# A change to a kernel

A Trainium2 kernel in raw Bass. Each change is traced through the code before it is run; then its result is given, and at the end why.

## The inputs

From the reference program:

~~~python
D_MODEL = 1024
BATCH = 1
SEQ = 1024
DEPTH = 1
GDN_HEADS = 4
GDN_HEAD_DIM = 128
GDN_WIDTH = GDN_HEADS * GDN_HEAD_DIM
CONV_WIDTH = 4
CHUNK = 64
SWA_HEADS = 8
SWA_HEAD_DIM = 64
SWA_WIDTH = SWA_HEADS * SWA_HEAD_DIM
DILATED_PATTERNS = ((128, 1), (512, 4), (2048, 16))
NUM_BUCKETS = 32
MAX_DISTANCE = 2048
MIX_WIDTH = GDN_WIDTH + SWA_WIDTH
IN_SIZES = (GDN_WIDTH, GDN_WIDTH, GDN_WIDTH, GDN_WIDTH, GDN_HEADS, GDN_HEADS,
            SWA_WIDTH, SWA_WIDTH, SWA_WIDTH)
IN_COLS = sum(IN_SIZES)
D_FF = ((-(-8 * D_MODEL // 3)) + 255) // 256 * 256
RMS_EPS = 1e-6
DEPTH_2 = 2
GRID_W = 64
CTX_LEN = 256
HEAD_DIM = 64
RWKV_HEADS = 6
GQA_Q_HEADS = 6
GQA_KV_HEADS = 2
GQA_REP = GQA_Q_HEADS // GQA_KV_HEADS
NA_HEADS = 4
RWKV_W = RWKV_HEADS * HEAD_DIM
GQA_W = GQA_Q_HEADS * HEAD_DIM
GQA_KV_W = GQA_KV_HEADS * HEAD_DIM
NA_W = NA_HEADS * HEAD_DIM
D_MIX = RWKV_W + GQA_W + NA_W
DECAY_RANK = 32
ICLR_RANK = 32
D_IN = sum(_SPLIT_SIZES)
Q_BLOCK = 128
NA_WIN_ROWS = 8
def setup_inputs(seed=0):
    out = dict(first_inputs(seed))
    for name, value in second_inputs(seed + 1).items():
        if name != "x":
            out[name + "_2"] = value
    return out
def setup_inputs(seed=0):
    import zlib
    import numpy as np
    out = dict(_drawn_inputs(seed))
    spreads = {}
    factors = {'ctx_2': 8.0,
     'c_ctx_2': 5.988,
     'b_mod_2': 8.0,
     'decay_w2_2': 8.0,
     'iclr_a0_2': 3.223,
     'iclr_a2_2': 2.901,
     'rwkv_k_k_2': 28.338,
     'rwkv_k_a_2': 8.0,
     'rwkv_gn_g_2': 8.0,
     'rwkv_gn_b_2': 64.0,
     'gqa_q_norm_2': 8.0,
     'gqa_k_norm_2': 8.0,
     'na_rpb_2': 64.0,
     'ln_b_2': 4.155}
    for name, (base, spread) in spreads.items():
        noise = np.random.default_rng([zlib.crc32(name.encode()), seed]).standard_normal(out[name].shape)
        drawn = base * np.exp(spread * noise) if base else spread * noise
        out[name] = __import__('jax').numpy.asarray(drawn.astype(out[name].dtype))
    for name, factor in factors.items():
        out[name] = (out[name] * factor).astype(out[name].dtype)
    return out
~~~

## The kernel

This version passes the check below. Parts that the changes do not touch are left out, as marked.

~~~python
import numpy as np
from contextlib import ExitStack
import concourse.bass as bass
from concourse import mybir
F32 = mybir.dt.float32
ALU = mybir.AluOpType
ACT = mybir.ActivationFunctionType
AX_X = mybir.AxisListType.X
ds = bass.ds
P = 128
TOP = 53208
D = 1024
KT = D // P
SEQ = 1024
# ... lines 15 to 20 left out
FFT = FF // P
# ... lines 22 to 25 left out
GH, GN = 4, SEQ // P
# ... lines 27 to 58 left out
        same = (i[:, None] // (2 * s)) == (i[None, :] // (2 * s))
        lev.append(same & (i[:, None] // s % 2 == 1) & (i[None, :] // s % 2 == 0))
    halves = lambda m: np.concatenate([m[0:64, 0:64], m[64:P, 64:P]], 0).astype(np.float32)
# ... lines 62 to 80 left out
    def __init__(self, nc, ctx, name, start=0):
        self.sem = ctx.enter_context(nc.semaphore(name))
        self.planned = start
class Steps:
    def __init__(self, signal, names, iterations, by=1):
        names = names.split() if isinstance(names, str) else names
        self.sem, self.base, self.by = signal.sem, signal.planned, by
        self.index = {name: i for i, name in enumerate(names)}
        assert len(self.index) == len(names)
        signal.planned += by * len(names) * iterations
    def at(self, it, name):
        return it * (self.by * len(self.index)) + (self.base + self.by * (self.index[name] + 1))
    def last(self, it, name):
        return it * (self.by * len(self.index)) + (self.base + self.by * (self.index[name] + 1 - len(self.index)))
    def before(self, it, n):
        return it * (self.by * len(self.index)) + (self.base + self.by * n)
class Core:
    def __init__(self, nc, ctx, io):
        self.nc, self.io = nc, io
        self.arena = ctx.enter_context(nc.sbuf_tensor("arena", [P, TOP], F32))
        self.psum = ctx.enter_context(nc.psum_tensor("psum", [P, 8, 512], F32))
        self.pe = Signal(nc, ctx, "pe_step", CREDIT)
        self.act = Signal(nc, ctx, "act_step", CREDIT)
        self.dve = Signal(nc, ctx, "dve_step", CREDIT)
        self.pool = Signal(nc, ctx, "pool_step", CREDIT)
        self.stage_end = Signal(nc, ctx, "stage_end")
        self.w_in = [Signal(nc, ctx, f"weights_in{i}") for i in range(8)]
        self.unit_used = [0] * 8
        self.moved = [Signal(nc, ctx, f"moved{i}") for i in range(24)]
        self.stored = [Signal(nc, ctx, f"stored{i}") for i in range(4)]
        self.stages = []
        self.W = self.arena[:, 0:8192]
        self.C = self.arena[:, 8192:8192 + NCONST]
        self.free0 = 8192 + NCONST
    def const(self, name, n=None):
        a, w = CONST[name]
        if name == "levT64":
            return self.C[:, a + n * 64:a + (n + 1) * 64]
        if n is not None:
            return self.C[:, a + n * P:a + (n + 1) * P]
        return self.C[:, a:a + w]
# ... lines 122 to 131 left out
    def __init__(self, core, nc, ctx, name, bank0):
        self.nc, self.io, self.arena, self.W, self.C, self.free0 = nc, core.io, core.arena, core.W, core.C, core.free0
        self.psum = core.psum[:, bank0:8, :]
        self.pe = Signal(nc, ctx, name + "_pe_step", CREDIT)
        self.act = Signal(nc, ctx, name + "_act_step", CREDIT)
        self.dve = Signal(nc, ctx, name + "_dve_step", CREDIT)
        self.pool = Signal(nc, ctx, name + "_pool_step", CREDIT)
        self.stage_end = Signal(nc, ctx, name + "_stage_end")
        self.moved = [Signal(nc, ctx, f"{name}_moved{i}") for i in range(12)]
        self.stages = []
class Room:
    def __init__(self, *areas):
        self.areas = [list(a) for a in areas]
# ... lines 145 to 149 left out
class Stage:
    steps, gap = 0, 2
    def __init__(self, core):
        self.c = core
        self.beside, self.second = [], []
        core.stages.append(self)
        core.stage_end.planned += 4
        self.meet = core.stage_end.planned
    def pace(self, n):
# ... lines 159 to 171 left out
    def drive(self, program, meets):
        side, second = self.beside_steps(self.beside, program, meets), self.beside_steps(self.second, program, meets)
# ... lines 174 to 179 left out
        for _ in main or ():
            pass
        for _ in side:
            pass
        for _ in second:
# ... lines 185 to 198 left out
                stage.leave(meets)
# ... lines 200 to 207 stand in the diff
        rest = tiles[len(tiles) % 2:]
        self.units = [rest[i:i + 2] for i in range(0, len(rest), 2)]
# ... lines 210 to 216 left out
        self.S = {s: take(half, P) for s in ("S1", "S2", "S4")}
# ... lines 218 to 223 left out
        self.weights, self.landed, self.done = {}, {}, {}
        loads = ([("alone", 2)] if self.alone else []) + [(u, 2 * (u % 2) + i) for u in range(self.N) for i in range(2)]
        for u, chunk in loads:
            core.w_in[chunk].planned += 16
            self.weights[u, chunk % 2] = (core.w_in[chunk].sem, core.w_in[chunk].planned)
        def store(u, kind, rows):
            signal = self.sems[kind][u % 2 if kind == "21" else 0]
            self.done[u, kind] = (signal.sem, signal.planned)
            signal.planned += 16 * len(rows)
# ... lines 233 to 239 stand in the diff
                store(u, "x", [self.units[u][i][1] for i in self.early[u]])
# ... lines 241 to 254 left out
        self.s_pe, self.s_act, self.s_dve = Steps(core.pe, pe, 1), Steps(core.act, act, 1), Steps(core.dve, dve, 1)
# ... lines 256 to 258 left out
        self.steps, self.next_loads = (3 if self.alone else 0) + 8 * self.N, lambda sp: None
# ... lines 260 to 264 left out
    def chunk(self, i):
        return self.c.W[:, i * 1024:i * 1024 + 1024].rearrange("p (k f) -> p k f", k=KT)
# ... lines 267 to 277 left out
    def wait_stored(self, eng, row):
        for sem, value in self.landed[row]:
            eng.wait_ge(sem, value)
    def wait_room(self, eng, u, kind):
        sem, value = self.done[u, kind]
        if value:
            eng.wait_ge(sem, value)
    def sp(self, sp):
        E, A = self.s_pe, self.s_act
        def load(u, chunk, col):
            sp.dma_start(self.chunk(chunk), self.w[:, :, col:col + P]).then_inc(self.weights[u, chunk % 2][0], 16)
# ... lines 289 to 297 left out
        if self.alone:
            load("alone", 2, self.alone[0])
        for i in range(2):
# ... lines 301 to 307 stand in the diff
                        load(1, 2 + x, self.units[1][x][0])
                sp.wait_ge(A.sem, A.at(0, f"alone{i}"))
# ... lines 310 to 315 left out
        for u in range(self.N):
            for n in range(8):
# ... lines 318 to 329 left out
                if n == 7 and u + 2 < self.N:
                    sp.wait_ge(E.sem, E.at(0, f"P4_{u}"))
# ... lines 332 to 347 stand in the diff
                pe.wait_ge(*self.weights[u, i])
            if self.early[u]:
                if u:
                    pe.wait_ge(Dv.sem, Dv.at(0, f"u2_{u - 1}"))
                elif self.alone:
# ... lines 353 to 359 left out
            for p, b, left, right in self.ORDER:
                if u == 0 and self.alone and b < 3 and p in ("P1", "P5", "P6"):
                    pe.wait_ge(A.sem, A.at(0, f"alone{b}"))
# ... lines 363 to 382 left out
                L, R = self.left(u, left), self.B[right]
# ... lines 384 to 388 left out
    def apply(self, act, dst, src, row):
        kind = self.function(row)
        if kind == "eighth":
            return act.activation(dst, src, ACT.Copy, scale=0.125)
        return act.activation(dst, src, ACT.Silu) if kind else act.copy(dst, src)
# ... lines 394 to 400 stand in the diff
                act.copy(dst, ps[:, i, 0:n]).then_inc(A.sem, 1)
                yield
        for u, unit in enumerate(self.units):
# ... lines 404 to 409 left out
            for n in range(8):
# ... lines 411 to 416 left out
                if n == 1:
                    act.wait_ge(E.sem, E.at(0, f"P1_{u}"))
                    self.wait_room(act, u, "21")
                    act.copy(self.block(u, "21"), ps[:, 0, :]).then_inc(A.sem, 1)
# ... lines 421 to 430 left out
        ps, E, A, Dv, B = self.c.psum, self.s_pe, self.s_act, self.s_dve, self.B
# ... lines 432 to 441 left out
        def right_sum(t, x, y, after=None):
# ... lines 443 to 494 left out
        for _ in range(self.steps):
            yield
        for signal, value in self.end.items():
            pool.wait_ge(signal.sem, value)
class GatedPairs(Stage):
# ... lines 500 to 508 left out
        self.S = [{s: room.take(core, half, P) for s in ("S1", "S2", "S4")} for _ in range(2)]
# ... lines 510 to 519 left out
        self.s_pe, self.s_act, self.s_dve = Steps(core.pe, pe, 1), Steps(core.act, act, 1), Steps(core.dve, dve, 1)
# ... lines 521 to 525 left out
        core.unit_used[6] = core.unit_used[7] = 0
        self.steps = 7 * self.N
# ... lines 528 to 539 left out
        E = self.s_pe
# ... lines 541 to 549 left out
    def run_pe(self, pe):
        E, A, Dv = self.s_pe, self.s_act, self.s_dve
        for u in range(self.N):
            self.wait_weights(pe, u)
            for p, b, left, right in self.ORDER:
# ... lines 555 to 569 left out
                L, R = self.left(u, left), self.B[right]
# ... lines 571 to 577 left out
        E, A, Dv = self.s_pe, self.s_act, self.s_dve
        ps = self.c.psum
# ... lines 580 to 596 left out
    def silu(self, act, u, i, j):
        act.wait_ge(self.s_dve.sem, self.s_dve.at(0, f"c{u}_{i + 1}{j + 1}"))
        act.activation(self.g[i][j], self.g[i][j], ACT.Silu).then_inc(self.s_act.sem, 1)
    def run_dve(self, dve):
        E, A, Dv, B = self.s_pe, self.s_act, self.s_dve, self.B
        def left_sums(u, first):
            L = lambda name: self.left(u, name)
# ... lines 604 to 655 left out
class TokenNorm(Stage):
    def __init__(self, core, room, src, n, g, dst):
        super().__init__(core)
        self.src, self.n, self.g, self.dst = src, n, g, dst
        self.rows, self.zs, self.st = room.take(core, n, D), room.take(core, 2, D), room.take(core, n, 2)
        self.sems = (core.w_in[4:8] + core.stored)[0:n]
        self.base = [s.planned for s in self.sems]
        for s in self.sems:
            s.planned += 16
        self.s_pe = Steps(core.pe, [f"t{t}_{h}" for t in range(n) for h in range(2)], 1)
# ... lines 666 to 673 stand in the diff
    def sp(self, sp):
        for t in range(self.n):
            sp.dma_start(self.rows[:, t, :], self.src[t * P:(t + 1) * P, :]).then_inc(self.sems[t].sem, 16)
# ... lines 677 to 683 stand in the diff
                for k in range(4):
                    ins = pe.transpose(self.c.psum[:, 2 * (t % 2) + h, k * P:(k + 1) * P],
                                       self.zs[:, t % 2, (4 * h + k) * P:(4 * h + k + 1) * P], self.c.const("ident"))
                ins.then_inc(E.sem, 1)
    def half(self, t, h):
        return [(k, self.dst[:, k, t * P:(t + 1) * P], self.c.psum[:, 2 * (t % 2) + h, k % 4 * P:(k % 4 + 1) * P])
                for k in range(4 * h, 4 * h + 4)]
    def run_act(self, act):
        E, A, Dv = self.s_pe, self.s_act, self.s_dve
        for i in range(self.n + 2):
# ... lines 694 to 699 stand in the diff
                    ins = act.activation(dst, src, ACT.Copy, scale=self.g(k))
                ins.then_inc(A.sem, 1)
    def run_dve(self, dve):
        E, A, Dv = self.s_pe, self.s_act, self.s_dve
        for i in range(self.n + 2):
            if i < self.n:
# ... lines 706 to 709 left out
                dve.tensor_tensor_reduce(self.zs[:, i % 2, :], x, x, 1.0, 0.0, ALU.mult, ALU.add, self.st[:, i, 0:1])
                dve.drain().then_inc(Dv.sem, 1)
            if 0 < i <= self.n:
# ... lines 713 to 720 stand in the diff
                    ins = dve.tensor_scalar(dst, src, self.g(k), None, ALU.mult)
                ins.then_inc(Dv.sem, 1)
class Tile:
    def __init__(self, src, dst, at=None, scale=None, shift=None, gate=None):
        self.src, self.dst, self.at, self.scale, self.shift, self.gate = src, dst, at, scale, shift, gate
class TokenPairs(Stage):
    def __init__(self, core, room, w, lhs, first, n, sums=None, spare=None, low=None, after=()):
        super().__init__(core)
        self.w, self.x, self.first, self.n, self.sums, self.after, self.rows = w, lhs, first, n, sums, after, None
        self.half, self.U = (w.shape[1] if sums else len(w)) // 2, 2 if sums else 1
        self.passes = n // (2 * self.U)
        last = 2 if sums else 3
# ... lines 733 to 737 left out
        self.parts = [(k, min(k + 4, self.half)) for k in range(0, self.half, 4)]
# ... lines 739 to 755 left out
        C = len(self.cuts)
# ... lines 757 to 759 left out
        for p in range(self.passes):
# ... lines 761 to 765 left out
            else:
                dve += left(3, p) + [f"u2_{p}_0", f"v_{p}_0"] + left(1, p + 1) + left(2, p + 1) + [f"c{p}_0_22", f"c{p}_0_12"]
                dve += left(4, p + 1) + [f"c{p}_0_21"]
        self.s_pe, self.s_act, self.s_dve = Steps(core.pe, pe, 1), Steps(core.act, act, 1), Steps(core.dve, dve, 1)
# ... lines 770 to 776 stand in the diff
        return (2 * p, 2 * p + 1) if self.U == 1 else (4 * p + j, 4 * p + 2 + j)
    def ready(self, t):
        p, j, b = (t // 2, 0, t % 2) if self.U == 1 else (t // 4, t % 2, t % 4 // 2)
        A, Dv = self.s_act, self.s_dve
# ... lines 781 to 791 left out
        i, row = {"A11": (0, a), "A12": (h, a), "A21": (0, b), "A22": (h, b), "S3": (0, b), "S4": (h, a)}[name]
# ... lines 793 to 808 left out
    def sp(self, sp):
        E, C = self.s_pe, len(self.cuts)
# ... lines 811 to 832 left out
    def run_pe(self, pe):
        E, A, Dv, C = self.s_pe, self.s_act, self.s_dve, len(self.cuts)
        J = range(self.U)
        for p in range(self.passes):
            for n, (x, b, left, right) in enumerate(self.ORDER):
                for c, (k0, k1) in enumerate(self.cuts):
                    if self.sums:
                        i = (7 * p + n) * C + c
                        pe.wait_ge(self.c.w_in[i % 8].sem, self.in_base[i % 8] + 16 * (i // 8 + 1))
                    elif p == 0 and right[0] == "B":
                        for k in range(4 * (right == "B21" or right == "B22"), 4 + 4 * (right == "B21" or right == "B22")):
                            pe.wait_ge(self.c.w_in[k].sem, self.in_base[k] + 16)
# ... lines 845 to 863 left out
                    R = self.right(right, 7 * p + n, c)
                    for k in range(k0, k1):
                        g = self.parts[k // 4]
                        for j in J:
                            ins = pe.matmul(self.bank(j, b), self.left(p, j, left, *g)[:, k - g[0], :], R[:, k - k0, :],
                                            start=(x in ("P1", "P5", "P6", "P7") and k == 0), stop=(k == self.half - 1),
# ... lines 870 to 875 stand in the diff
            for x, b, _, _ in self.ORDER:
                for c in range(C):
                    for j in range(self.U) if c == C - 1 else ():
                        if x == "P1":
                            act.wait_ge(E.sem, self.end("P1", p))
                            self.wait_room(act, p, j, 1)
                            act.copy(self.block(p, j, "21"), self.bank(j, 0)).then_inc(A.sem, 1)
                        if x == "P2":
                            act.wait_ge(E.sem, self.end("P2", p))
                            self.wait_room(act, p, j, 0)
                            act.copy(self.block(p, j, "11"), self.bank(j, 0)).then_inc(A.sem, 1)
                    yield
    def run_dve(self, dve):
        E, A, Dv, C = self.s_pe, self.s_act, self.s_dve, len(self.cuts)
# ... lines 890 to 912 left out
        def right_sum(t, x, y, chunks, after=None):
# ... lines 914 to 968 left out
    def __init__(self, lane, room, product, tiles, kind, rows, dst=None, again=False, extra=(), slots=2):
        super().__init__(lane)
        self.product, self.tiles, self.kind, self.dst, self.again, self.extra = product, tiles, kind, dst, again, extra
        self.row_src, self.slots = rows, slots
        n, take = len(tiles), lambda *shape: room.take(lane, *shape)
        product.rows, self.n = self, n
        self.x, self.z = take(2, D), take(2, D)
        self.sq = take(2, D) if again or kind == "ln" else None
        self.rows, self.st = {name: take(D) for name in rows}, take(2, 4)
        self.groups = [(t, t + 1) for t in range(0, n, 2)]
        self.work = {"rms": 6 if again else 4, "ln": 7}[kind]
        self.per = self.work + (2 if dst is not None else 0)
        self.lead = 2 if extra else 0
        self.steps = self.lead + self.per * len(self.groups)
# ... lines 983 to 994 left out
        turned = lambda ts: [f"t{t}_{h}" for t in ts for h in range(2)]
# ... lines 996 to 1009 left out
        self.s_pe, self.s_act, self.s_dve = Steps(lane.pe, pe, 1), Steps(lane.act, act, 1), Steps(lane.dve, dve, 1)
# ... lines 1011 to 1013 left out
        for sem, value in self.product.ready(t):
            eng.wait_ge(sem, value)
    def x_landed(self, t):
        before = sum(1 for e in range(len(self.extra)) if e == t % 2)
# ... lines 1018 to 1024 left out
        c, E, Dv = self.c, self.s_pe, self.s_dve
# ... lines 1026 to 1033 left out
        for _ in range(self.lead):
# ... lines 1035 to 1052 left out
        E, A, Dv, ident = self.s_pe, self.s_act, self.s_dve, self.c.const("ident")
# ... lines 1054 to 1081 left out
        at = self.tile(t).at
# ... lines 1083 to 1086 left out
        E, A, Dv = self.s_pe, self.s_act, self.s_dve
# ... lines 1088 to 1134 left out
        E, A, Dv = self.s_pe, self.s_act, self.s_dve
# ... lines 1136 to 1217 left out
class DownSums(Stage):
    def __init__(self, lane, buf, w, sums):
        super().__init__(lane)
        self.b, self.w, self.sums, self.half = buf, w, sums, FFT // 2
        self.base = [lane.moved[8 + i].planned for i in range(2)]
        lane.moved[8].planned += 32 * self.half
        lane.moved[9].planned += 64 * self.half
        self.s_dve = Steps(lane.dve, "t1 t3 t2 t4", self.half)
        self.steps = 5 * self.half
# ... lines 1227 to 1241 left out
    def run_dve(self, dve):
        Dv = self.s_dve
        B = lambda i, j: self.b[:, i - 1, 512 * (j - 1):512 * j]
# ... lines 1245 to 1257 left out
    def __init__(self, lane, room, cond, w, par, bias, ms, gates):
        super().__init__(lane)
        take = lambda *shape: room.take(lane, *shape)
        self.cond, self.w, self.par, self.ms, self.gates, self.bias_src = cond, w, par, ms, gates, bias
        self.sc, self.ring, self.acc = take(KT, 2), take(2, 4, 512), take(4, 512)
        self.bias, self.row = take(2, D)[0:1], take(2, 512)[0:1]
        self.pieces = [(l, i) for l in range(2) for i in range(6)]
        self.ring_base = [lane.moved[i].planned for i in range(2)]
        self.row_base = [lane.moved[2 + i].planned for i in range(2)]
        lane.moved[4].planned += 32
        self.bias_in = lane.moved[4].planned
        for l, i in self.pieces:
            for s in range(2):
                lane.moved[s].planned += 16
            for c in range(self.conds(l, i)) if i > 3 else ():
                lane.moved[2 + c].planned += 16
        self.row_end = [lane.moved[2 + i].planned for i in range(2)]
        self.steps = 4 * len(self.pieces) + 4
        self.names = [f"p{p}_{c}" for p, (l, i) in enumerate(self.pieces) for c in range(self.conds(l, i) if i > 3 else 1)]
        dve = []
        for step, done in enumerate(self.events()):
            dve += [f"h{step // 4}_{step % 4 // 2}"] if step % 2 and step // 4 < len(self.pieces) else []
            dve += [f"p{done[0]}_{done[1]}"] if done else []
        self.s_pe, self.s_dve = Steps(lane.pe, self.names, 1), Steps(lane.dve, dve, 1)
        self.s_act = Steps(lane.act, "silu", 1)
# ... lines 1283 to 1291 left out
        c, Dv = self.c, self.s_dve
# ... lines 1293 to 1314 left out
        ps, ones, Dv = self.c.psum[:, 0, :], self.c.const("ones"), self.s_dve
        last = None
# ... lines 1317 to 1336 left out
        ps, stores, E, Dv = self.c.psum[:, 0, :], [0, 0], self.s_pe, self.s_dve
        dve.wait_ge(self.s_act.sem, self.s_act.at(0, "silu"))
# ... lines 1339 to 1376 left out
class GdnPrep(Stage):
    def __init__(self, core, gemm, proj, cw, outs, buf):
        super().__init__(core)
        self.gemm, self.proj, self.cw, self.outs = gemm, proj, cw, outs
        n = SEQ + 3
        self.raw = [buf[:, i * 1028:i * 1028 + n] for i in range(3)]
        self.cv = [buf[:, 3084 + i * SEQ:3084 + (i + 1) * SEQ] for i in range(3)]
        self.sq = [buf[:, 6156 + i * SEQ:6156 + (i + 1) * SEQ] for i in range(2)]
        self.base = [core.moved[i].planned for i in range(3)]
        for i in range(3):
            core.moved[i].planned += 16 * GH
        self.s_pool = Steps(core.pool, "pads", 1)
        self.s_pe = Steps(core.pe, "sum0 sum1", GH)
        self.s_act = Steps(core.act, "silu0 sq0 silu1 sq1 silu2 std0 std1", GH)
        self.s_dve = Steps(core.dve, "conv0 conv1 conv2 out0 out1", GH)
        self.steps = 9 * GH
# ... lines 1393 to 1420 left out
    def run_act(self, act):
        A, E, Dv = self.s_act, self.s_pe, self.s_dve
        def silu(h, i):
# ... lines 1424 to 1446 left out
    def run_dve(self, dve):
        A, Dv = self.s_act, self.s_dve
# ... lines 1449 to 1469 left out
        dve.wait_ge(self.s_pool.sem, self.s_pool.at(0, "pads"))
# ... lines 1471 to 1483 left out
class GdnGates(Stage):
    def __init__(self, core, hT, w, par, beta, g, buf):
        super().__init__(core)
# ... lines 1487 to 1515 stand in the diff
        act.wait_ge(self.s_dve.sem, self.s_dve.at(0, "biased"))
        act.activation(self.t[2], self.t[1], ACT.Abs).then_inc(self.s_act.sem, 1)
        act.wait_ge(self.s_act.sem, self.s_act.at(0, "abs"))
        act.activation(self.t[2], self.t[2], ACT.Exp, scale=-1.0).then_inc(self.s_act.sem, 1)
        act.wait_ge(self.s_act.sem, self.s_act.at(0, "exp"))
        act.activation(self.t[3], self.t[2], ACT.Ln, bias=1.0).then_inc(self.s_act.sem, 1)
# ... lines 1522 to 1530 stand in the diff
        dve.tensor_scalar(self.t[4], self.t[1], 0.0, None, ALU.max).then_inc(self.s_dve.sem, 1)
        yield
        dve.wait_ge(self.s_act.sem, self.s_act.at(0, "ln"))
# ... lines 1534 to 1543 left out
class Gdn(Stage):
# ... lines 1545 to 1547 left out
        self.q, self.k, self.v, self.beta, self.g, self.out = q, k, v, beta, g, out
# ... lines 1549 to 1567 left out
        self.prod = [p for r in range(-1, self.RN + 1) for p in self.order(r)]
        self.place = {p: i for i, p in enumerate(self.prod)}
        self.on_act = {p: p[:2] in ("gr", "tA", "vt", "tD") or p[0] in "ywuzo" for p in self.prod}
        self.s_pe = Steps(core.pe, self.prod, 1)
# ... lines 1572 to 1578 left out
        self.s_act, self.s_dve, self.s_pool = Steps(core.act, act, 1), Steps(core.dve, dve, 1), Steps(core.pool, pool, 1)
    def order(self, r):
# ... lines 1581 to 1583 left out
        rest = lambda i: [f"kt{i}", f"vt{i}", f"tD{i}", f"kq{i}"] if inv else []
# ... lines 1585 to 1607 left out
        b, s, E, A, Dv = self.b, self.s_pool, self.s_pe, self.s_act, self.s_dve
# ... lines 1609 to 1659 left out
        b, s, A, Dv, O = self.b, self.s_pe, self.s_act, self.s_dve, self.s_pool
# ... lines 1661 to 1786 left out
    def run_act(self, act):
# ... lines 1788 to 1790 left out
        for r in range(-1, self.RN + 1):
            t, u = r % 2, (r + 1) % 2
            for name in self.order(r):
# ... lines 1794 to 1797 left out
                if p[:2] == "gr":
                    act.wait_ge(Dv.sem, Dv.at(0, f"dd{i}@{r}"))
                    D = b[f"D{i}{u}"]
# ... lines 1801 to 1908 left out
    def __init__(self, core, room, mix, gate_rows, onorm, gate):
        super().__init__(core)
        self.mix, self.gate_rows, self.onorm = mix, gate_rows, onorm
        self.gate, self.sq = gate, room.take(core, GH, SEQ)
        self.base = [core.moved[i].planned for i in range(2)]
        for i in range(2):
            core.moved[i].planned += 16 * (GH // 2)
        self.s_pe = Steps(core.pe, "sum", GH)
        self.s_act = Steps(core.act, [f"{x}{h}" for h in range(GH) for x in ("sq", "sum")] + [f"std{h}" for h in range(GH)], 1)
        self.s_dve = Steps(core.dve, "out", GH)
        self.steps = 2 * GH + 1 + 4 * GH
# ... lines 1920 to 2271 left out
    def __init__(self, core, rel, table, flat, band, buf):
        super().__init__(core)
        self.rel, self.table, self.flat, self.band = rel, table, flat, band
        self.r = buf[0:BUCKETS + 1, 0:BH]
        self.t = buf[0:BUCKETS + 1, 8:8 + GELEN]
        self.f = buf[0:BH, 8 + GELEN:8 + 2 * GELEN]
        self.base = core.moved[0].planned
        core.moved[0].planned += 16 * 4
        self.steps = 12
        self.s_pe = Steps(core.pe, "f", 1)
        self.s_act = Steps(core.act, "f", 1)
# ... lines 2283 to 2312 left out
    def __init__(self, core, pairs):
        super().__init__(core)
        self.pairs = pairs
        for i in range(len(pairs)):
            core.moved[i].planned += 16
        self.loaded = [core.moved[i].planned for i in range(len(pairs))]
# ... lines 2319 to 2324 left out
PARAM = {}
# ... lines 2326 to 2331 left out
RT = 3
SEGS = ((0, CTX), (CTX, TOK2))
NCH = TOK2 // P
# ... lines 2335 to 3007 left out
    def __init__(self, core, room, y, bonus, gate, mix, par):
        super().__init__(core)
        self.y, self.bonus, self.gate, self.mix, self.par = y, bonus, gate, mix, par
        self.a = [room.take(core, TOK2) for _ in range(2)]
        self.b2, self.bo, self.g, self.t = [room.take(core, TOK2) for _ in range(4)]
        self.m = self.b2
        self.base = [core.moved[i].planned for i in range(3)]
        for i, n in enumerate((1, NCH, 2)):
            core.moved[i].planned += 16 * n * RT
        self.s_pe = Steps(core.pe, "mean0 mean1 var0 var1", RT)
        self.s_act = Steps(core.act, "mean0 mean1 sq var0 var1 std", RT)
        self.s_dve = Steps(core.dve, "sum cen out", RT)
        self.steps = 16 * RT
# ... lines 3021 to 3114 left out
class GqaPrep(Stage):
    def __init__(self, core, gemm, proj, kx, vx, cos, sin, par, at):
        super().__init__(core)
        self.gemm, self.proj, self.kx, self.vx, self.par = gemm, proj, kx, vx, par
        R = core.region
        self.cos, self.sin = R(at, SEQ), R(at + SEQ, SEQ)
        self.cos_src, self.sin_src = cos, sin
        at += 2 * SEQ
        self.x, self.sq, self.rot = R(at, 2, TOK2), R(at + 2 * TOK2, 2, TOK2), R(at + 4 * TOK2, SEQ)
        self.base = [core.moved[8 + i].planned for i in range(2)]
        self.out = [core.moved[i].planned for i in range(2)]
        for j in range(4):
            core.moved[8 + j % 2].planned += 16
            core.moved[j % 2].planned += 16 if j < 3 else 96
        self.v_out = core.moved[2].planned
        core.moved[2].planned += 96
        self.tab = core.moved[10].planned
        core.moved[10].planned += 32
        self.s_pe = Steps(core.pe, "sum rot", 4)
        self.s_act = Steps(core.act, "sq std", 4)
        self.s_dve = Steps(core.dve, "norm out", 4)
        self.steps = 22
# ... lines 3137 to 3198 left out
    def run_act(self, act):
# ... lines 3200 to 3204 left out
        def std(j):
            act.wait_ge(E.sem, E.at(j, "sum"))
            scale = 1.0 if j < 3 else 1.0 / 64
# ... lines 3208 to 3248 left out
GRID, WIN_R, WIN_C = 64, 8, 16
# ... lines 3250 to 3256 left out
def na_masks():
    rows = SEQ // GRID
# ... lines 3259 to 3268 left out
    def __init__(self, core, pad, band):
        super().__init__(core)
        self.pad, self.band = pad, band
        core.moved[0].planned += 16
        self.end = core.moved[0].planned
# ... lines 3274 to 3283 left out
    _at += _n
# ... lines 3285 to 3291 stand in the diff
    dram = lambda name, *shape: nc.dram_tensor(name, shape, F32, kind="Internal").ap()
    proj = dram("proj2", 29 * P, TOK2)
# ... lines 3294 to 3298 left out
    for l in range(2):
        last = l == 1
        par = lambda name, i=0, l=l: p2[:, l, PARAM2[name][0] + i:PARAM2[name][0] + i + 1]
        gates = [10, 11, 12, 18, 19, 20, 27, 28]
# ... lines 3303 to 3309 stand in the diff
        na_band.gap, prep.gap = 5, 6
        gemm.beside = [na_band, prep, GqaPrep(side, gemm, proj, kx, vx, a["rope_cos"], a["rope_sin"], par, x_at)]
        gemm.pace = lambda n: n < 8 or 11 <= n < 16 or n >= 20
        rwkv = Rwkv(core, rw, fac, y_dir, [(top - 64 - 10 * 384, top - 64), (h_at, h_at + KT * TOK2), (big, top - 64 - 10 * 384)],
                    (side.stage_end.sem, prep.meet))
# ... lines 3315 to 3320 left out
        gqa = Attention(core, room, 3, TOK2, TOK2, units,
# ... lines 3322 to 3324 left out
                        pair_room=Room((x_at, x_at + KT * TOK2)), sems=core.stored[0:3], ahead=True)
# ... lines 3326 to 3332 stand in the diff
            out = [(s.q[:, i, :], row(21 + it)), (s.k[:, i, :], row(23 + it)), (s.v[:, i, :], row(25 + it))]
# ... lines 3334 to 3347 left out
        na = Attention(core, Room((big, top)), 2, TOK2, TOK2, units, na_loads, lambda it, q: h[:, 6 + it, q * P:(q + 1) * P],
                  extra=(2 * NA_SLOTS * GRID,), pool_bias=na_bias, once=[(masks.rearrange("p a b -> p (a b)"), a["na_masks"])],
                  gate=lambda it: row(27 + it), home=gqa, extra_room=room, sems=core.w_in[4:7],
                  start=([(gqa.s_dve.sem, last_of_pair), (core.lanes[1].stage_end.sem, out.meet)],
                         [(core.stage_end.sem, gqa.meet)]))
# ... lines 3353 to 3363 left out
        rows = {"gate0": row_of(gate_rows[l][0], 0), "g": row_of(a["rows"], 2 + l), "b": row_of(a["rows"], 4 + l)}
# ... lines 3365 to 3367 left out
        prod = TokenPairs(core, room, [a["w_out_2"][l][k * P:(k + 1) * P, :] for k in range(KT)], h, first, len(tiles),
# ... lines 3369 to 3406 left out
def program(nc, a, upto=999, first=0):
    with ExitStack() as ctx:
        core = Core(nc, ctx, a)
        core.lanes = [Lane(core, nc, ctx, "side", 4), Lane(core, nc, ctx, "aside", 6)]
        R = core.region
# ... lines 3412 to 3415 left out
        pcol = lambda name, i=0, n=1: par[:, PARAM[name][0] + i:PARAM[name][0] + i + n]
        p2 = R(at, 2, NPAR2)
# ... lines 3418 to 3420 left out
        ms = R(at, 2, 2 * KT * 2).rearrange("p l (f c) -> p l f c", c=2)
        at += 8 * KT
        fac = R(at, 2, RT, NCH * 2).rearrange("p d j (c x) -> p d j c x", x=2)
        at += 2 * RT * NCH * 2
        h_at = at
        h, hT = R(h_at, KT, TOK2), R(h_at, KT, SEQ)
        big = h_at + KT * TOK2
        x_home = nc.dram_tensor("x_home", (TOK2, D), F32, kind="Internal").ap()
        gate_rows = [[nc.dram_tensor(f"gate{l}{c}", (1, D), F32, kind="Internal").ap() for c in range(2)] for l in range(2)]
        proj = nc.dram_tensor("proj1", (28 * P, SEQ), F32, kind="Internal").ap()
# ... lines 3431 to 3436 left out
        w_in = kview(a["w_in"])
        order = [0, 4, 8, 1, 5, 9, 2, 6, 10, 3, 7, 11] + list(range(16, 28)) + [12, 13, 14, 15]
        side = core.lanes[0]
        beta, g = R(big, 32), R(big + 32, 32)
        qkv = [R(big + 64 + i * GH * SEQ, GH * SEQ) for i in range(3)]
        rest = big + 64 + 3 * GH * SEQ
        mixT = hT
        flat = nc.dram_tensor("bias_flat", (BH, GELEN), F32, kind="Internal").ap()
# ... lines 3445 to 3456 stand in the diff
            shifted = lambda j: bass.AP(band.tensor, (2 * it + j) * P * GELEN + P - 1, [[GELEN - 1, P], [1, SEQ]])
# ... lines 3458 to 3462 left out
        att = Attention(core, room, BH // 2, SEQ, SEQ, units, loads, lambda it, q: mixT[:, 4 + it, q * P:(q + 1) * P],
                        sems=core.w_in[0:3], start=([(core.stage_end.sem, gemm.meet)], [(core.stage_end.sem, gdn.meet)]),
# ... lines 3465 to 3469 left out
        prod = TokenPairs(core, room, [token(a["w_out"], k) for k in range(KT)], mixT, 0, SEQ // P, after={0: (core.stage_end.sem, gdn.meet), 2: (att.s_dve.sem, att.s_dve.at(0, f"out{3 * att.per - 1}"))})
# ... lines 3471 to 3475 left out
        late = big + (FFT - 10) * SEQ
        ffn.beside = [Modulation(core.lanes[1], Room((late, late + 10 * SEQ)), cond, a["w_mod_2"], lambda l: p2[:, l, 0:24],
                                 [a["b_mod_2"][l:l + 1, 2 * D:3 * D] for l in range(2)], ms, gate_rows)]
        sums = [nc.dram_tensor(f"down_sum{t}", (FF // 2, 512), F32, kind="Internal").ap().rearrange("(k p) f -> p k f", p=P)
# ... lines 3480 to 3483 left out
        scale, shift = [[lambda k, i=i, c=c: ms[:, 0, i * KT + k, c:c + 1] for c in range(2)] for i in (1, 0)]
        tiles = [Tile(token(x_home, 2 + t), token(x_home, 2 + t), (2 + t) * P, scale[0], shift[0]) for t in range(SEQ // P)]
        extra = [Tile(token(a["ctx_2"], t), None, t * P, scale[1], shift[1]) for t in range(CTX // P)]
        room = Room((big + FFT * SEQ, TOP))
# ... lines 3488 to 3494 stand in the diff
def emit(nc, core):
# ... lines 3496 to 3555 left out
~~~

## The check

Each version is built for the chip and then run in the instruction-level simulator with its race detector on. The run must end, and the outputs must be finite and agree with the reference within bounds. A version can fail by a data race, a semaphore race, a deadlock, NaN or inf, wrong values, a read of memory that it has not written, or a refusal by the build. The simulator fills memory that was never written with NaN and refuses most reads of bytes that still belong to an earlier tile.

## Change 1, to the kernel above

~~~diff
--- before.py
+++ after.py
@@ -200,8 +200,9 @@
 class PairProj(Stage):
     ORDER = (("P1", 0, "A11", "B11"), ("P5", 1, "S1", "T1"), ("P6", 2, "S2", "T2"), ("P7", 3, "S3", "T3"),
              ("P2", 0, "A12", "B21"), ("P3", 1, "S4", "B22"), ("P4", 3, "A22", "T4"))
-    def __init__(self, core, w, tiles, x, first, out, room, eighth=(), silu=(), late=(), keep=False):
+    def __init__(self, core, w, tiles, x, first, out, room, eighth=(), silu=(), late=(), keep=False, early_tokens=()):
         super().__init__(core)
+        self.early_tokens = early_tokens
         self.w, self.out, self.x, self.first, half = w, out, x, first, KT // 2
         self.eighth, self.silu = eighth, silu
         self.alone = tiles[0] if len(tiles) % 2 else None
@@ -233,7 +234,8 @@
             for row in rows:
                 self.landed.setdefault(row, []).append((signal.sem, signal.planned))
         if self.alone:
-            for kind in ("11", "12") + (("x",) if first else ()):
+            self.parts = (("11", first, 512), ("x", 0, first), ("12", first + 512, 512))
+            for kind, _, _ in self.parts:
                 store(-1, kind, [self.alone[1]])
         for u, (a, b) in enumerate(self.units):
             if self.early[u]:
@@ -301,7 +303,7 @@
             load(0, i, self.units[0][i][0])
         if self.alone:
             row = self.alone[1]
-            for i, (kind, at, n) in enumerate((("11", self.first, 512), ("12", self.first + 512, 512), ("x", 0, self.first))):
+            for i, (kind, at, n) in enumerate(self.parts):
                 if i == 2:
                     sp.wait_ge(E.sem, E.at(0, f"alone{i}"))
                     for x in range(2):
@@ -332,16 +334,25 @@
                     for i in range(2):
                         load(u + 2, 2 * (u % 2) + i, self.units[u + 2][i][0])
                 yield
+    def odd(self, pe, i):
+        _, at, n = self.parts[i]
+        pe.wait_ge(*self.weights["alone", 0])
+        for k in range(KT):
+            ins = pe.matmul(self.c.psum[:, i, 0:n], self.chunk(2)[:, k, :], self.x[:, k, at:at + n],
+                            start=(k == 0), stop=(k == KT - 1))
+        ins.then_inc(self.s_pe.sem, 1)
+    def first_products(self, pe):
+        for sem, value in self.early_tokens:
+            pe.wait_ge(sem, value)
+        for i in range(2):
+            self.odd(pe, i)
     def run_pe(self, pe):
         ps, E, A, Dv = self.c.psum, self.s_pe, self.s_act, self.s_dve
         first = self.first
         if self.alone:
-            pe.wait_ge(*self.weights["alone", 0])
-            for i, (n0, n1) in enumerate(((first, first + 512), (first + 512, first + 1024), (0, first))):
-                for k in range(KT):
-                    ins = pe.matmul(ps[:, i, 0:n1 - n0], self.chunk(2)[:, k, :], self.x[:, k, n0:n1],
-                                    start=(k == 0), stop=(k == KT - 1))
-                ins.then_inc(E.sem, 1)
+            for i in range(3):
+                if i == 2 or not self.early_tokens:
+                    self.odd(pe, i)
                 yield
         for u in range(self.N):
             for i in range(2):
@@ -394,7 +405,7 @@
     def run_act(self, act):
         ps, E, A, Dv = self.c.psum, self.s_pe, self.s_act, self.s_dve
         if self.alone:
-            for i, (kind, n) in enumerate((("11", 512), ("12", 512), ("x", self.first))):
+            for i, (kind, _, n) in enumerate(self.parts):
                 act.wait_ge(E.sem, E.at(0, f"alone{i}"))
                 self.wait_room(act, -1, kind)
                 dst = self.xs[:, 0, :] if kind == "x" else self.block(0, kind)
@@ -666,8 +677,9 @@
         act, dve = [], []
         for i in range(n + 2):
             act += [f"sd{i}"] if i < n else []
+            act += [f"zs{i - 1}"] if 0 < i <= n else []
             dve += [f"ss{i}"] if i < n else []
-            dve += [f"zs{i - 1}"] if 0 < i <= n else []
+            dve += [f"ri{i - 1}"] if 0 < i <= n else []
             act += [f"ev{i - 2}"] if i > 1 else []
             dve += [f"ev{i - 2}"] if i > 1 else []
         self.s_act, self.s_dve = Steps(core.act, act, 1), Steps(core.dve, dve, 1)
@@ -677,7 +689,7 @@
     def run_pe(self, pe):
         E, A, Dv = self.s_pe, self.s_act, self.s_dve
         for t in range(self.n):
-            pe.wait_ge(Dv.sem, Dv.at(0, f"zs{t}"))
+            pe.wait_ge(A.sem, A.at(0, f"zs{t}"))
             for h, s in ((0, A), (1, Dv)):
                 if t > 1:
                     pe.wait_ge(s.sem, s.at(0, f"ev{t - 2}"))
@@ -694,6 +706,10 @@
             if i < self.n:
                 act.wait_ge(Dv.sem, Dv.at(0, f"ss{i}"))
                 act.activation(self.st[:, i, 1:2], self.st[:, i, 0:1], ACT.Sqrt, scale=1.0 / D, bias=EPS).then_inc(A.sem, 1)
+            if 0 < i <= self.n:
+                t = i - 1
+                act.wait_ge(Dv.sem, Dv.at(0, f"ri{t}"))
+                act.activation(self.zs[:, t % 2, :], self.rows[:, t, :], ACT.Copy, scale=self.st[:, t, 1:2]).then_inc(A.sem, 1)
             if i > 1:
                 act.wait_ge(E.sem, E.at(0, f"t{i - 2}_0"))
                 for k, dst, src in self.half(i - 2, 0):
@@ -713,8 +729,7 @@
                 t = i - 1
                 dve.wait_ge(A.sem, A.at(0, f"sd{t}"))
                 dve.reciprocal(self.st[:, t, 1:2], self.st[:, t, 1:2])
-                dve.drain()
-                dve.tensor_scalar(self.zs[:, t % 2, :], self.rows[:, t, :], self.st[:, t, 1:2], None, ALU.mult).then_inc(Dv.sem, 1)
+                dve.drain().then_inc(Dv.sem, 1)
             if i > 1:
                 dve.wait_ge(E.sem, E.at(0, f"t{i - 2}_1"))
                 for k, dst, src in self.half(i - 2, 1):
@@ -770,7 +785,7 @@
         for j in range(self.chunks):
             x, c = divmod(j, C)
             core.unit_used[j % 8] = self.s_pe.at(0, f"{self.ORDER[x % 7][0]}_{x // 7}_{c}" if sums else f"P4_{self.passes - 1}_0")
-        self.steps = 7 * C * self.passes
+        self.steps, self.next_products = 7 * C * self.passes, None
     def end(self, x, p):
         return self.s_pe.at(0, f"{x}_{p}_{len(self.cuts) - 1}")
     def tiles(self, p, j):
@@ -870,6 +885,12 @@
                                             skip_group_check=True)
                     ins.then_inc(E.sem, 1)
                     yield
+        if self.next_products:
+            self.next_products(pe)
+    def turned(self, t):
+        last, r = self.passes - 1, self.rows
+        return [(r.s_act.sem, r.s_act.at(0, f"ev{t}")), (r.s_dve.sem, r.s_dve.at(0, f"ev{t}")),
+                (self.s_act.sem, self.s_act.at(0, f"c{last}_0_11")), (self.s_dve.sem, self.s_dve.at(0, f"c{last}_0_12"))]
     def run_act(self, act):
         A, E, C = self.s_act, self.s_pe, len(self.cuts)
         for p in range(self.passes):
@@ -1487,29 +1508,46 @@
         self.hT, self.w, self.par, self.beta, self.g = hT, w, par, beta, g
         self.wb = buf[:, 0:64].rearrange("p (k c) -> p k c", k=KT)
         self.t = [buf[:, 64 + i * 32:96 + i * 32] for i in range(5)]
+        self.sum = buf[:, 224:224 + SEQ]
         core.moved[0].planned += 16
         self.loaded = core.moved[0].planned
-        self.steps = 4
-        self.s_pe = Steps(core.pe, "proj", 1)
-        self.s_act = Steps(core.act, "beta expa abs exp ln", 1)
+        self.steps = 6
+        self.s_pe = Steps(core.pe, "halves proj", 1)
+        self.s_act = Steps(core.act, "copy beta expa abs exp ln", 1)
         self.s_dve = Steps(core.dve, "biased pos g", 1)
     def run_pool(self, pool):
         pool.dma_start(self.wb, self.w).then_inc(self.c.moved[0].sem, 16)
     def run_pe(self, pe):
         yield
         pe.wait_ge(self.c.moved[0].sem, self.loaded)
+        for s in range(2):
+            for k in range(KT // 2):
+                for j, at in enumerate((0, 64)):
+                    ins = pe.matmul(self.c.psum[at:at + 8, s, :], self.wb[:, 4 * j + k, :], self.hT[:, 4 * j + k, 512 * s:512 * s + 512],
+                                    start=(k == 0), stop=(k == KT // 2 - 1), skip_group_check=True)
+        ins.then_inc(self.s_pe.sem, 1)
+        yield
+        yield
+        pe.wait_ge(self.s_act.sem, self.s_act.at(0, "copy"))
+        ident = self.c.const("ident")
         for n in range(GN):
-            for k in range(KT):
-                ins = pe.matmul(self.c.psum[:, 0, 8 * n:8 * n + 8], self.hT[:, k, n * P:(n + 1) * P], self.wb[:, k, :],
-                                start=(k == 0), stop=(k == KT - 1))
+            for at in (0, 64):
+                ins = pe.matmul(self.c.psum[:, 2, 8 * n:8 * n + 8], self.sum[at:at + 8, n * P:(n + 1) * P], ident[at:at + 8, at:at + 8],
+                                start=(n == 0 and at == 0), stop=(at == 64), skip_group_check=True)
         ins.then_inc(self.s_pe.sem, 1)
     def run_act(self, act):
         yield
         yield
+        act.wait_ge(self.s_pe.sem, self.s_pe.at(0, "halves"))
+        for at in (0, 64):
+            ins = act.copy(self.sum[at:at + 8, :], self.c.psum[at:at + 8, 0:2, :].rearrange("p a b -> p (a b)"))
+        ins.then_inc(self.s_act.sem, 1)
+        yield
+        yield
         yield
         v4 = lambda a: a.rearrange("p (n h) -> p n h", h=GH)
         act.wait_ge(self.s_pe.sem, self.s_pe.at(0, "proj"))
-        z = self.c.psum[:, 0, 0:64].rearrange("p (n c) -> p n c", c=8)
+        z = self.c.psum[:, 2, 0:64].rearrange("p (n c) -> p n c", c=8)
         act.wait_ge(self.s_dve.sem, self.s_dve.at(0, "biased"))
         act.activation(v4(self.beta), z[:, :, 0:4], ACT.Sigmoid).then_inc(self.s_act.sem, 1)
         act.activation(self.t[0][:, 0:4], self.par[:, 0:4], ACT.Exp).then_inc(self.s_act.sem, 1)
@@ -1522,9 +1560,11 @@
     def run_dve(self, dve):
         yield
         yield
+        yield
+        yield
         v4 = lambda a: a.rearrange("p (n h) -> p n h", h=GH)
         dve.wait_ge(self.s_pe.sem, self.s_pe.at(0, "proj"))
-        z = self.c.psum[:, 0, 0:64].rearrange("p (n c) -> p n c", c=8)
+        z = self.c.psum[:, 2, 0:64].rearrange("p (n c) -> p n c", c=8)
         dve.tensor_tensor(v4(self.t[1]), z[:, :, 4:8], self.par[:, 4:8].unsqueeze(1).broadcast_to([P, GN, GH]),
                           ALU.add).then_inc(self.s_dve.sem, 1)
         dve.wait_ge(self.s_dve.sem, self.s_dve.at(0, "biased"))
@@ -3285,7 +3325,7 @@
 NPAR2 = _at
 def row_of(src, i, n=P):
     return src[i:i + 1, :].broadcast_to([n, src.shape[1]])
-def second_block(nc, core, a, p2, fac, ms, gate_rows, h, h_at, x_home):
+def second_block(nc, core, a, p2, fac, ms, gate_rows, h, h_at, x_home, prod):
     R = core.region
     x_at, side = h_at + KT * TOK2, core.lanes[0]
     big, top = x_at + KT * TOK2, TOP
@@ -3303,7 +3343,8 @@
         order = [9, 0, 3, 6, 1, 4, 7, 2, 5, 8, 17, 16, 13, 14, 15] + list(range(21, 27)) + gates
         room = Room((big, top))
         gemm = PairProj(core, kview(a["w_in_2"][l]), [(t * P, t) for t in order], h, CTX, proj, room, eighth=(21, 22), silu=gates,
-                        late=(0, 1, 2, 13, 14, 15, 21, 22, *gates) if last else ())
+                        late=(0, 1, 2, 13, 14, 15, 21, 22, *gates) if last else (), early_tokens=prod.turned(5 if last else 3))
+        prod.next_products = gemm.first_products
         na_band = NaBand(side, a["rpb_pad"][l], band)
         prep = RwkvPrep(side, gemm, proj, par, core.W[:, 4096:4096 + 4 * 384], a["lowrank"][l], rw, fac,
                         [(x_at, x_at + KT * TOK2), (room.areas[0][0], top), (4096 + 4 * 384, 8192)])
@@ -3326,7 +3367,7 @@
         rwkv.next_loads = gqa.first_loads
         out = RwkvOut(core.lanes[1], Room((0, 8192)), y_dir, rw["bonus"], proj[10 * P:13 * P, :], h, par)
         gqa.beside = [out]
-        gqa.pace = lambda n: 2
+        gqa.pace = lambda n: 0 if n < 2 else 2 + (n % 6 == 2)
         masks = R(8192 - len(NA_KINDS) * NA_KEYS, len(NA_KINDS), NA_KEYS)
         def na_loads(it, s):
             tab, i = s.extra[0][:, it % 2, :].rearrange("p (j e c) -> p j e c", j=2, c=GRID), s.slot(it)
@@ -3445,12 +3486,12 @@
         band = nc.dram_tensor("bias_band", (BH * P * GELEN,), F32, kind="Internal").ap()
         gemm = PairProj(core, w_in, [(t * P + (8 if t >= 16 else 0), t) for t in order], hT, 0, proj,
                         Room((rest + 8300, TOP), (4096, 8192)), eighth=(16, 17, 18, 19), silu=(12, 13, 14, 15), keep=True)
-        gemm.beside = [GdnGates(side, hT, w_in[:, :, 16 * P:16 * P + 8], pcol("gates", 0, 8), beta, g, R(big + 64, 224)),
+        gemm.beside = [GdnGates(side, hT, w_in[:, :, 16 * P:16 * P + 8], pcol("gates", 0, 8), beta, g, R(rest, 224 + SEQ)),
                        GdnPrep(side, gemm, proj, pcol("conv_w", 0, 48), qkv, R(rest, 8300)),
                        DilatedBias(side, a["rel_bias"], a["dilated"], flat, band.rearrange("(h p i) -> h p i", h=BH, p=P),
                                    R(rest, 8 + 2 * GELEN))]
         gemm.beside[1].gap = 6
-        gemm.pace = lambda n: n < 6 or (n >= 16 and (n % 2 == 0 or n >= 88))
+        gemm.pace = lambda n: n < 8 or (n >= 16 and (n % 2 == 0 or n >= 88))
         gdn = Gdn(core, Room((rest, TOP), (0, 8192), (h_at + 4 * SEQ, h_at + 8 * SEQ)), *qkv, beta, g, mixT)
         def loads(it, s):
             row = lambda x: proj[(16 + x + it) * P:(17 + x + it) * P, 0:SEQ]
@@ -3488,7 +3529,7 @@
         prod = TokenPairs(core, room, kview(a["w_down"]), act, 0, SEQ // P, sums, h[:, :, TOK2 - 512:TOK2], after={6: (core.stage_end.sem, ffn.meet)})
         prod.beside = [TokenRows(core.lanes[1], room, prod, tiles, "rms", {"g": row_of(a["rows"], 1)}, h, extra=extra, slots=1)]
         prod.pace = lambda n: n in (3, 4) or 36 <= n < 48 or n >= 78
-        second_block(nc, core, a, p2, fac, ms, gate_rows, h, h_at, x_home)
+        second_block(nc, core, a, p2, fac, ms, gate_rows, h, h_at, x_home, prod)
         core.stages = core.stages[first:upto]
         emit(nc, core)
     return [type(x).__name__ for x in core.stages]
~~~

### Trace

1. Inventory of the diff, in order.
   - `PairProj`: new `early_tokens`. `self.parts` reorders the odd tile to ("11", 256..768), ("x", 0..256), ("12", 768..1280) on banks 0, 1, 2. New `odd` and `first_products`.
   - `TokenNorm`: the scaling of `zs` moves from DVE to ACT. DVE now signals `ri`.
   - `TokenPairs`: `next_products` runs at the end of `run_pe`; `turned` lists four waits.
   - `GdnGates`: `halves` in lane banks 0 and 1, copy to `self.sum`, `proj` in lane bank 2. Steps go from 4 to 6, and the buffer moves to `R(rest, 1248)`.
   - `second_block` takes `prod`; both paces change.

2. Is `self.parts` defined wherever it is read? It is set under `if self.alone`. The first block has 12+12+4 = 28 tiles, so no odd tile; the readers in `sp`, `run_pe` and `run_act` sit under the same test, and `first_products` is hooked up only for the second block's gemm. The second has 15+6+8 = 29. Planned stores and SP's loop both go through `self.parts`, so increments and targets keep one order. `alone0..2` keep their banks 0, 1, 2, and the later `P1`, `P5`, `P6` wait for `alone{b}` with b = 0, 1, 2. SP refills chunk 2 at i == 2, after `alone2`, the last reader of that chunk.

3. Are the early reads of h safe? Part 0 reads columns 256..768, part 1 reads 0..256. In the first hand-over tiles sit at `(2 + t) * P`, so tile 3 ends at 768 and `turned(3)` covers it; context tiles come from `extra`, whose lead steps go first. That `prod` also uses `h[:, :, TOK2 - 512:TOK2]`, columns 768..1280, as spare space; neither early part reads there. In the second, `turned(5)` with tile t at t*128 again ends at 768. ACT and DVE are strict FIFO, so their `ev` counts cover earlier tiles. Remaining TokenRows writes go to columns from 768 up.

4. Are banks 0 and 1 free? The last ACT reader of bank 0 is the "11" copy, waited for as `c{last}_0_11`. Bank 1 collects P5 and P3, and `c{last}_0_12` is its final DVE reader. With U = 2 the mapping `bank(j, b)` is left out; j = 0 waits fit a mapping of three banks per j. `run_pe` increments `core.pe` for every product of `prod` before `first_products` adds `alone0` and `alone1`, so the counts stay consecutive. TokenRows counts on its lane's semaphore.

5. Can PE wait for itself? It waits for `ev3` at the end of `prod`, so the tile 3 transposes must precede it in PE program order. FF = 2816, half = 11, C = 6 fits the pace, so n runs 0..83. Side steps: 2 (n = 3, 4), 12 (n = 36..47), 6 (n = 78..83). TokenRows takes 2 lead steps plus 6 per pair: tiles 0..3 need 2+12 = 14, done at n = 47. Six steps of the last pair follow later and are not awaited. ACT and DVE side steps placed before `c1_0_*` can need only PE side steps at the same or earlier positions, which precede `first_products`.

6. The same question for layer 0's `prod`: five passes, probably 35 steps. `ev5` belongs to the third pair and comes by step 27 if the work is "ln" (7+2 each). Its pace is in the left-out lines, so this stays open. Tiles 4 and 5 are ready after pass 2, around n = 21, which leaves about fourteen slots.

7. Can the weights arrive while PE is still in `prod`? SP loads chunk 2 on its own queue. `unit_used` records PE steps of `prod`'s products, and all those precede `first_products`. Whether SP waits for `prod`'s meeting before `load("alone", ...)` is left out; the per-unit bookkeeping points to prefetch without it. Such a meeting would be a deadlock.

8. `TokenNorm`, i = 0: ss0, sd0. i = 1: ss1; DVE waits sd0 and signals ri0 on a drain; ACT runs sd1, then zs0 after ri0. PE t0 waits zs0. i = 2: reuse of `zs` slot 0 by ss2 is protected in left-out lines, which the old PE reader also needed; waiting for t0 now also implies zs0 is complete. ACT runs sd2, zs1, ev0, matching the name list. Last, i = n: zs{n-1}, ev{n-2}; i = n+1: ev only. ri{t} follows ss{t} on DVE, so the scratch write to `zs` and the landed row are both ordered before ACT. No cycle appears.

9. `GdnGates` buffer: t[4] ends at 224 and `sum` takes 224..1248 of 1248. It shares `rest` with the next two stages on the same lane; those two already shared that space, separated by the lane's meeting. It no longer overlaps `qkv`.

10. `halves`: M = 8 at partitions 0 and 64, different quadrants of one bank, so each `start` clears only its own quadrant. The two halves of KT use chunks 4j+k = 0..3 and 4..7. ACT copies two banks of 512 into 1024 columns after `halves`. Partitions 8..63 of `sum` are never read: the consumers take `at:at + 8`.

11. `proj`: `start` at n = 0, at = 0 clears bank 2's bits; the at = 64 product adds. For n = 1, at = 0 finds clear bits in columns 8..15 and overwrites, then at = 64 adds; n = 7 ends at column 63. Values equal the full sum transposed. `ident[64:72, 64:72]` is an 8x8 identity and both operands start at partition 64.

12. Do those two products collide? They use row tiles 0 and 64 and write the same bank and quadrants. The Trainium skill's PSUM page says writes from different row tiles of one tiling mode into one bank × quadrant raise `PSUM_COLLISION`, measured from 4 columns up; here there are 8. Nothing waits between them. This is a real hardware hazard. Both are on one engine, however; TensorE's page has matmuls start and finish in program order, and an order-based race detector would see them as ordered. It remains the riskiest item.

13. Steps: PE works at positions 1 and 3, ACT at 2 and 5, DVE from 4; `biased` precedes ACT's read of z, so the two engines do not meet in bank 2. Six steps plus gap 2 match `n < 8`. Lane bank 2 is physical bank 6, and no stage on the other lane runs beside this gemm.

14. `gqa.pace` returning 0, 0, 3, 2, ... only moves steps; any left over are drained, and `na` waits for `out.meet`.

15. Weighing: values, counts and buffers close in the printed lines. Open risks are the row-tile pair of step 12 (a race if checked) and the hidden pace or SP entry of steps 6 and 7 (deadlock). The riskiest new access is the early read of h, closed by `turned` and the 768-column limit. The likelier forecast is a pass.

Verdict before the run: it passes the check (chance of passing: 70 in 100).

### Result

The version failed with a data race.

~~~text
PsumBankConflict: PSUM bank conflict (core 0): PE WRITE(psum) and the earlier PE WRITE(psum) both use PSUM bank 6, partitions 0-31, and nothing orders them: the earlier instruction is PE instruction #93 and engine PE is only synchronized with PE instructions through #84. PSUM collision: two Tensor Engine matmuls from different row tiles (stationary operands at SBUF partitions 0 and 64, tiling mode 32x128) write the same PSUM bank quadrant (partitions 0-127 and 0-127) without ordering. The PE array runs different row tiles of one tiling mode concurrently; on trn2 this is NRT error 1004 (PSUM_COLLISION) at 4 or more fp32 columns per matmul and silently wrong sums at 1-2 columns.
Prior Instruction I-1440 :  PE Matmult wait:S[side_act_step]>=1025 out=[dt.float32@psum_set+3072:[[4096, 128], [1, 8]]] in=[dt.float32@arena_set+8192:[[53208, 8], [1, 8]], dt.float32@arena_set+33069:[[53208, 8], [1, 128]]] start_tensor_calc=True stop_tensor_calc=False tile_size=(32, 128) tile_position=(0, 0) 
Current Instruction I-1441 :  PE Matmult out=[dt.float32@psum_set+3072:[[4096, 128], [1, 8]]] in=[dt.float32@arena_set+3413568:[[53208, 8], [1, 8]], dt.float32@arena_set+3438381:[[53208, 8], [1, 128]]] start_tensor_calc=False stop_tensor_calc=True tile_size=(32, 128) tile_position=(64, 0) 
~~~

## Trying a fix

Step 12 found this pair: I-1440 and I-1441 are the n = 0 products of `proj` at partitions 0 and 64, and `psum_set+3072` is lane bank 2, physical bank 6. The repair tried here is a completion wait between the two row tiles' writes, not just queue order.

~~~diff
--- before.py
+++ after.py
@@ -1513,5 +1513,5 @@
         self.loaded = core.moved[0].planned
         self.steps = 6
-        self.s_pe = Steps(core.pe, "halves proj", 1)
+        self.s_pe = Steps(core.pe, "halves low proj", 1)
         self.s_act = Steps(core.act, "copy beta expa abs exp ln", 1)
         self.s_dve = Steps(core.dve, "biased pos g", 1)
@@ -1531,9 +1531,11 @@
         pe.wait_ge(self.s_act.sem, self.s_act.at(0, "copy"))
         ident = self.c.const("ident")
-        for n in range(GN):
-            for at in (0, 64):
+        for at, name in ((0, "low"), (64, "proj")):
+            for n in range(GN):
                 ins = pe.matmul(self.c.psum[:, 2, 8 * n:8 * n + 8], self.sum[at:at + 8, n * P:(n + 1) * P], ident[at:at + 8, at:at + 8],
                                 start=(n == 0 and at == 0), stop=(at == 64), skip_group_check=True)
-        ins.then_inc(self.s_pe.sem, 1)
+            ins.then_inc(self.s_pe.sem, 1)
+            if name == "low":
+                pe.wait_ge(self.s_pe.sem, self.s_pe.at(0, name))
     def run_act(self, act):
         yield
~~~

All eight products of row tile 0 finish before the first of row tile 64, so one wait covers every pair. The single `start` clears the bank first; the other low products overwrite their own columns and the high ones add. The lane's PE count grows by one, planned and signalled alike, and the wait needs only earlier PE work. The hand-over into `first_products` comes later in the program and may still hide a fault. Chance of passing: 72 in 100.

The patched version passed the check.

The run confirms that completion of `low` orders the row-tile-0 products before those at partition 64, and that no second fault shows in the simulator; the patched version was not run on a chip. The patch cures the fault and keeps the split contraction. It gives up only the possible overlap of the two row tiles. The printed code shows no other place that needs the mend.

## Why change 1 failed

The deciding rule is in the Trainium skill's PSUM page: different row tiles of one tiling mode may not write one bank and quadrant unsynchronized, even from one engine. Before the change, each `proj` product contracted over all 128 partitions of `hT`, so no second row tile existed.

A chip would be harmed: the page reports error 1004 measured at four or more fp32 columns, and here there are eight. No chip run of this kernel is shown.

The trace in hindsight. Step 12 found the exact pair and rule and rightly called the hazard real, but wrongly expected the check to miss it: "an order-based race detector would see them as ordered". The check's detector does not take program order as ordering between row tiles of one tiling mode. The Trainium skill's TensorE page shows matmuls of different row tiles running concurrently, with starts about 4 ns apart. The printed slices at 0 and 64, the shared output and the missing wait were enough to forecast the failure.

Step 15 also contradicts step 12: it names the early read of h as riskiest after step 12 gave that place to the row-tile pair.

The pass of the patched version shows that the suspicions of steps 6 and 7 did not materialise in the simulator.

To carry over. When a change makes matmuls whose operands start at different row tiles, by splitting a contraction or otherwise, check whether they write the same PSUM bank and quadrant with no wait between them. TensorE's program order does not make such a pair safe when both matmuls are in one tiling mode.
